# A change to a kernel

A Trainium2 kernel in Tile. Each change is traced through the code before it is run; then its result is given, and at the end why.

## The inputs

From the reference program:

~~~python
D_MODEL = 1024
BATCH = 1
SEQ = 256
DEPTH = 2
DEC_BATCH = 1
DEC_SEQ = 32
PAST_LEN = 256
CHUNK = 64
N_META = 16
WINDOW = 128
WINDOW_CHUNKS = WINDOW // CHUNK
SWA_CACHE = min(WINDOW, PAST_LEN)
ATTN_HEADS = 8
ATTN_KV_HEADS = 2
HEAD_DIM = 64
GROUP = ATTN_HEADS // ATTN_KV_HEADS
ATTN_SCALE = HEAD_DIM ** -0.5
RET_HEADS = 8
RET_DK = 64
RET_DV = 64
ATTN_WIDTH = ATTN_HEADS * HEAD_DIM
KV_WIDTH = ATTN_KV_HEADS * HEAD_DIM
RET_QK_WIDTH = RET_HEADS * RET_DK
RET_V_WIDTH = RET_HEADS * RET_DV
MIX_WIDTH = ATTN_WIDTH + RET_V_WIDTH
IN_WIDTH = ATTN_WIDTH + 2 * KV_WIDTH + 2 * RET_QK_WIDTH + 2 * RET_V_WIDTH
SPLIT_POINTS = (ATTN_WIDTH,
                ATTN_WIDTH + KV_WIDTH,
                ATTN_WIDTH + 2 * KV_WIDTH,
                ATTN_WIDTH + 2 * KV_WIDTH + RET_QK_WIDTH,
                ATTN_WIDTH + 2 * KV_WIDTH + 2 * RET_QK_WIDTH,
                ATTN_WIDTH + 2 * KV_WIDTH + 2 * RET_QK_WIDTH + RET_V_WIDTH)
D_FF = 2816
ROPE_BASE = 10000.0
def setup_inputs(seed: int = 0) -> dict:
    key = jax.random.key(seed)
    ks = jax.random.split(key, 20)
    def nrm(k, shape, scale):
        return scale * jax.random.normal(k, shape, jnp.float32)
    def gain(k, shape):
        return 1.0 + 0.1 * jax.random.normal(k, shape, jnp.float32)
    return {
        'x_prompt': nrm(ks[0], (BATCH, SEQ, D_MODEL), 1.0),
        'x_sample': nrm(ks[1], (DEC_BATCH, DEC_SEQ, D_MODEL), 1.0),
        'cache_swa_k': nrm(ks[2], (DEPTH, DEC_BATCH, SWA_CACHE, ATTN_KV_HEADS, HEAD_DIM), 1.0),
        'cache_swa_v': nrm(ks[3], (DEPTH, DEC_BATCH, SWA_CACHE, ATTN_KV_HEADS, HEAD_DIM), 1.0),
        'state_ret': nrm(ks[4], (DEPTH, DEC_BATCH, RET_HEADS, RET_DK, RET_DV), 1.0),
        'meta_tokens': nrm(ks[5], (N_META, D_MODEL), 1.0),
        'w_in': nrm(ks[6], (DEPTH, D_MODEL, IN_WIDTH), D_MODEL ** -0.5),
        'w_out': nrm(ks[7], (DEPTH, MIX_WIDTH, D_MODEL), MIX_WIDTH ** -0.5),
        'attn_sinks': nrm(ks[8], (DEPTH, ATTN_HEADS), 0.5),
        'ffn1_w_in': nrm(ks[9], (DEPTH, D_MODEL, 2 * D_FF), D_MODEL ** -0.5),
        'ffn1_w_out': nrm(ks[10], (DEPTH, D_FF, D_MODEL), D_FF ** -0.5),
        'ffn2_w_in': nrm(ks[11], (DEPTH, D_MODEL, 2 * D_FF), D_MODEL ** -0.5),
        'ffn2_w_out': nrm(ks[12], (DEPTH, D_FF, D_MODEL), D_FF ** -0.5),
        'norm_ffn1_pre': gain(ks[13], (DEPTH, D_MODEL)),
        'norm_ffn1_post': gain(ks[14], (DEPTH, D_MODEL)),
        'norm_mix_pre': gain(ks[15], (DEPTH, D_MODEL)),
        'norm_mix_post': gain(ks[16], (DEPTH, D_MODEL)),
        'norm_ffn2_pre': gain(ks[17], (DEPTH, D_MODEL)),
        'norm_ffn2_post': gain(ks[18], (DEPTH, D_MODEL)),
        'final_norm': gain(ks[19], (D_MODEL,)),
    }
def setup_inputs(seed=0):
    import zlib
    import numpy as np
    out = dict(_drawn_inputs(seed))
    spreads = {}
    factors = {'attn_sinks': 8.0}
    for name, (base, spread) in spreads.items():
        noise = np.random.default_rng([zlib.crc32(name.encode()), seed]).standard_normal(out[name].shape)
        drawn = base * np.exp(spread * noise) if base else spread * noise
        out[name] = __import__('jax').numpy.asarray(drawn.astype(out[name].dtype))
    for name, factor in factors.items():
        out[name] = (out[name] * factor).astype(out[name].dtype)
    return out
~~~

## The kernel

This version passes the check below. Parts that the changes do not touch are left out, as marked.

~~~python
from contextlib import ExitStack
import numpy as np
import concourse.bass as bass
import concourse.tile as tile
from concourse import mybir
from concourse._compat import with_exitstack
F32 = mybir.dt.float32
F32R = mybir.dt.float32r
ACTF = mybir.ActivationFunctionType
ALU = mybir.AluOpType
AXX = mybir.AxisListType.X
P = 128
DM = 1024
KD = DM // P
DEPTH = 2
NMETA = 16
SEQ = 256
DEC = 32
CH = 64
N = NMETA + SEQ + DEC
SA = NMETA + SEQ
DFF = 2816
KF = DFF // P
INW = 2816
H = 8
HD = 64
TEND = SEQ + CH
EPS = 1e-6
TT = ((0, 128), (128, 128), (256, 48))
C_RK, C_RQ, C_RV, C_Q, C_K, C_G = 1280, 768, 1792, 0, 512, 2304
WIN = {1: (0, 80), 2: (0, 144), 3: (16, 208), 4: (80, 272)}
VP = {"E": (0, 80), "F": (80, 144), "G": (16, 144), "I": (144, 272), "S": (272, 304)}
PIECES = {1: (("E", 80),), 2: (("E", 80), ("F", 64)), 3: (("G", 128), ("I", 64)), 4: (("F", 64), ("I", 128))}
BUFS = 10
AHEAD = 8
RAWS = 4
def shape_tables():
    pos = np.concatenate([np.arange(CH - NMETA, TEND), np.arange(DEC)]).astype(np.float64)
    f = 10000.0 ** (-np.arange(HD // 2, dtype=np.float64) / (HD // 2))
    fr = np.tile(f, 4)
# ... lines 41 to 49 left out
    same = ((key >= 256) & (key < SA) & (qi < SA)) | ((key >= SA) & (qi >= SA))
# ... lines 51 to 70 left out
def tile_hybrid_step(ctx, tc, I, O):
    nc = tc.nc
    PE, ACT, DVE, POOL, SP = nc.tensor, nc.scalar, nc.vector, nc.gpsimd, nc.sync
    const = ctx.enter_context(tc.tile_pool(name="const", bufs=1))
    wp = ctx.enter_context(tc.tile_pool(name="wp", bufs=1))
    ap = ctx.enter_context(tc.tile_pool(name="ap", bufs=1))
    ps = ctx.enter_context(tc.tile_pool(name="ps", bufs=8, space=bass.MemoryType.PSUM))
    ctx.enter_context(tc.manual_schedule())
    def bank():
        return ps.tile([P, 512], F32, tag="bk", name="bk")
    chunks = []
    def ch_ffn_in(w):
        v = w.rearrange("(k p) (s c) -> p k s c", p=P, s=2)
        for g in range(KF // 2):
            for kk in range(KD // 2):
                chunks.append((v[:, 2 * kk:2 * kk + 2, :, g * 256:(g + 1) * 256], dict(k=2, s=2)))
    def ch_cols(w, c0, nk):
        v = w.rearrange("(k p) c -> p k c", p=P)
        for kk in range(nk // 2):
            chunks.append((v[:, 2 * kk:2 * kk + 2, c0:c0 + 512], dict(k=2)))
    def ch_pair(w, c0):
        v = w.rearrange("(k p) c -> p k c", p=P)
        for kk in range(KD // 4):
            chunks.append((v[:, 4 * kk:4 * kk + 4, c0:c0 + 256], dict(k=4)))
    def ch_qkv(w):
        v = w[:, 0:1024].rearrange("(k p) (s c) -> p k s c", p=P, s=2)
        for kk in range(KD // 2):
            chunks.append((v[:, 2 * kk:2 * kk + 2, :, 0:256], dict(k=2, s=2)))
    for l in range(DEPTH):
        ch_ffn_in(I["ffn1_w_in"][l])
        ch_cols(I["ffn1_w_out"][l], 0, KF)
        ch_cols(I["ffn1_w_out"][l], 512, KF)
        ch_qkv(I["w_in"][l])
        for c0 in (C_Q + 256, C_RK, C_RQ, C_RV, C_RK + 256, C_RQ + 256, C_RV + 256, C_G, C_G + 256):
            ch_pair(I["w_in"][l], c0)
        ch_cols(I["w_out"][l], 0, KD)
        ch_cols(I["w_out"][l], 512, KD)
        ch_ffn_in(I["ffn2_w_in"][l])
        ch_cols(I["ffn2_w_out"][l], 0, KF)
        ch_cols(I["ffn2_w_out"][l], 512, KF)
    raws, split = {}, {}
    st = {"dma": 0, "split": 0, "use": 0, "free": 0, "hold": False, "ramp": 0}
    def load_to(c):
        while st["dma"] < min(c, len(chunks)):
            src, dims = chunks[st["dma"]]
            r = wp.tile([P, 1024], F32, tag="raw", bufs=RAWS, name="raw")
            if "s" in dims:
                v = r.rearrange("p (k s c) -> p k s c", **dims)
                for s in range(2):
                    SP.dma_start(out=v[:, :, s], in_=src[:, :, s])
            else:
                SP.dma_start(out=r.rearrange("p (k c) -> p k c", **dims), in_=src)
            raws[st["dma"]] = r
            st["dma"] += 1
    def split_one():
        i = st["split"]
        load_to(i // 2 + 1)
        r = raws[i // 2][:, (i % 2) * 512:(i % 2) * 512 + 512]
        hi = wp.tile([P, 512], F32R, tag="hi", bufs=BUFS, name="hi")
        lo = wp.tile([P, 512], F32R, tag="lo", bufs=BUFS, name="lo")
        ACT.activation(out=hi, in_=r, func=ACTF.Copy)
        DVE.tensor_tensor(out=lo, in0=r, in1=hi.bitcast(F32), op=ALU.subtract)
        split[i] = (hi, lo)
        if i % 2:
            raws.pop(i // 2)
        st["split"] += 1
        load_to((i + 1) // 2 + RAWS)
    def advance(most=2):
        while most and st["split"] < min(st["free"] + AHEAD, 2 * len(chunks)) and not st["hold"]:
            split_one()
            most -= 1
    def piece():
        i = st["use"]
        st["use"] += 1
        while st["split"] <= i:
            split_one()
        return split.pop(i)
    threads = {"a": [], "r": []}
    clock = [0.0]
    later = []
    A, R = threads["a"], threads["r"]
    popped = {"a": 0.0, "r": 0.0}
    def tick(ns):
        clock[0] += ns
        advance()
        while later and later[0][0] <= clock[0]:
            later.pop(0)[1]()
        for nm, q in threads.items():
            if q and clock[0] - popped[nm] >= q[0][1]:
                fn, gap = q.pop(0)
                popped[nm] = clock[0]
                fn()
    def flush():
        while later:
            later.pop(0)[1]()
        while threads["a"] or threads["r"]:
            for q in threads.values():
                if q:
                    q.pop(0)[0]()
    def mm3(out, w, c, xh, xl, first, last):
        hi, lo = w
        a, b = hi[:, c * P:(c + 1) * P], lo[:, c * P:(c + 1) * P]
        PE.matmul(out=out, lhsT=a, rhs=xh, start=first, stop=False)
        PE.matmul(out=out, lhsT=b, rhs=xh, start=False, stop=False)
        PE.matmul(out=out, lhsT=a, rhs=xl, start=False, stop=last)
    def group4(nk, xh, xl, n, order, done):
        bk = [bank() for _ in range(4)]
        for k in range(nk - 4):
            w = piece()
            for m in range(4):
                mm3(bk[m][:, :n], w, m, xh(k), xl(k), k == 0, False)
            st["free"] += 1
            tick(1550)
        ws = [piece() for _ in range(4)]
        for i, m in enumerate(order):
            for j in range(4):
                k = nk - 4 + j
                mm3(bk[m][:, :n], ws[j], m, xh(k), xl(k), k == 0, k == nk - 1)
            done(m, bk)
            if i == 3:
                st["free"] += 4
            tick(1550)
        return bk
    def group2(xh, xl, n, done):
        bk = [bank() for _ in range(2)]
        for k in range(4):
            if k % 2 == 0:
                w = piece()
            for m in range(2):
                mm3(bk[m][:, :n], w, (k % 2) * 2 + m, xh(k), xl(k), k == 0, False)
            st["free"] += k % 2
            tick(775)
        ws = [piece() for _ in range(2)]
        for m in range(2):
            for k in range(4, 8):
                mm3(bk[m][:, :n], ws[(k - 4) // 2], (k % 2) * 2 + m, xh(k), xl(k), False, k == 7)
                if k == 5:
                    tick(775)
            done(m, bk)
            if m == 1:
                st["free"] += 2
            tick(775)
    def cload(name, shape, eng=ACT):
        t = const.tile(shape, F32, name="c_" + name)
        eng.dma_start(out=t, in_=I[name])
        return t
    xtok = []
    load_to(1)
    ident = cload("ident", [P, P])
    with tc.tile_pool(name="xin", bufs=1, reuse_waits="tile") as xin:
        for t, (t0, tn) in enumerate(TT):
            xt = xin.tile([P, DM], F32, name=f"xt{t}")
            if t == 0:
                ACT.dma_start(out=xt[0:NMETA], in_=I["meta_tokens"])
                ACT.dma_start(out=xt[NMETA:P], in_=I["x_prompt"][0, 0:P - NMETA])
            elif t == 1:
                ACT.dma_start(out=xt, in_=I["x_prompt"][0, P - NMETA:2 * P - NMETA])
            else:
                ACT.dma_start(out=xt[0:NMETA], in_=I["x_prompt"][0, 2 * P - NMETA:SEQ])
                ACT.dma_start(out=xt[NMETA:tn], in_=I["x_sample"][0])
            xtok.append(xt)
        load_to(4)
        gr = xin.tile([P, P], F32, name="gr")
        gnames = ["norm_ffn1_pre", "norm_ffn1_post", "norm_mix_pre", "norm_mix_post", "norm_ffn2_pre", "norm_ffn2_post"]
        for i, nm in enumerate(gnames):
            POOL.dma_start(out=gr[16 * i:16 * i + 16], in_=I[nm].rearrange("l (k p) -> (l k) p", p=P))
        ones = const.tile([P, P], F32, name="ones")
        DVE.memset(ones, 1.0)
        epst = const.tile([P, 1], F32, name="epst")
        DVE.memset(epst, EPS)
        gcol = const.tile([P, 96], F32, name="gcol")
        x = ap.tile([P, KD, N], F32, tag="x", name="x")
# ... lines 243 to 260 left out
    def gain(i, l, k):
        c = 16 * i + 8 * l + k
        return gcol[:, c:c + 1]
    rot = cload("rot", [P, 2, N], POOL)
    kdec = cload("kdec", [P, 4, H], POOL)
    gqt = cload("gq", [P, 4, DEC], POOL)
    fin = cload("fin", [P, 8], POOL)
    blk = cload("blk", [P, P], POOL)
    sinkp = const.tile([P, DEPTH, 4], F32, name="sinkp")
    sinks = const.tile([P, DEPTH, 2], F32, name="sinks")
    sinkm = const.tile([P, 2], F32, name="sinkm")
    sk = I["attn_sinks"]
    def sink_ap(off, dims):
        return bass.AP(tensor=sk.tensor, offset=off, ap=dims)
    for par in range(2):
        POOL.dma_start(out=sinkp[64 * par:64 * par + 64], in_=sink_ap(par, [[0, 64], [8, DEPTH], [2, 4]]))
    for b, h0 in enumerate((0, 2, 1, 3)):
        POOL.dma_start(out=sinks[32 * b:32 * b + 32], in_=sink_ap(h0, [[0, 32], [8, DEPTH], [4, 2]]))
        POOL.dma_start(out=sinkm[16 * b:16 * b + 16], in_=sink_ap(h0, [[0, 16], [4, 2]]))
    nsinkp = const.tile([P, DEPTH, 4], F32, name="nsinkp")
    nsinks = const.tile([P, DEPTH, 2], F32, name="nsinks")
    nsinkm = const.tile([P, 2], F32, name="nsinkm")
    def new_act():
        return [ap.tile([P, 4, N], F32R, tag="act", bufs=4, name="act") for _ in range(4)]
    def act_hi(k, ua, pre):
        ACT.activation(out=ua[k // 4][:, k % 4, T0:], in_=x[:, k, T0:], func=ACTF.Copy, scale=gain(*pre, k))
    def act_lo(k, ua, pre):
        DVE.scalar_tensor_tensor(out=ua[2 + k // 4][:, k % 4, T0:], in0=x[:, k, T0:], scalar=gain(*pre, k),
                                 in1=ua[k // 4][:, k % 4, T0:].bitcast(F32), op0=ALU.mult, op1=ALU.subtract)
    def stat_sq(k, acc):
        sq = ap.tile([P, N], F32, tag="sq", bufs=2, name="sq")
        ACT.activation(out=sq[:, T0:], in_=x[:, k, T0:], func=ACTF.Square)
        if k == 0:
            POOL.tensor_copy(acc[:, T0:], sq[:, T0:])
        else:
            POOL.tensor_tensor(out=acc[:, T0:], in0=acc[:, T0:], in1=sq[:, T0:], op=ALU.add)
    def small(name, tag=None, bufs=1):
        return ap.tile([P, N], F32, tag=tag or name, bufs=bufs, name=name)
    def pre_norm(pre, prev):
        ua = new_act()
        acc = small("acc")
        rb = small("rb")
        for k in range(KD + 1):
            if k < KD:
                if prev:
                    prev.step(k)
                act_hi(k, ua, pre)
            if k:
                act_lo(k - 1, ua, pre)
                stat_sq(k - 1, acc)
        st["hold"] = True
        def stats():
            b = bank()
            PE.matmul(out=b[:, T0:N], lhsT=ones, rhs=acc[:, T0:], start=True, stop=True)
            sd = small("sd")
            if prev is None:
                ACT.activation(out=sd[:, T0:], in_=b[:, T0:N], func=ACTF.Sqrt, scale=1.0 / DM, bias=epst)
            else:
                DVE.scalar_tensor_tensor(out=sd[:, T0:], in0=b[:, T0:N], scalar=1.0 / DM, in1=prev.se[:, T0:], op0=ALU.mult,
                                         op1=ALU.add)
                ACT.activation(out=sd[:, T0:], in_=sd[:, T0:], func=ACTF.Sqrt)
            DVE.reciprocal(out=rb[:, T0:], in_=sd[:, T0:])
            st["hold"] = False
        return (lambda k: ua[k // 4][:, k % 4, T0:]), (lambda k: ua[2 + k // 4][:, k % 4, T0:]), rb, stats
    T0 = 0
    class Post:
        def __init__(self, post):
            self.post = post
            self.yg = ap.tile([P, 4, N], F32, tag="act", bufs=4, name="yg")
            self.acc = small("acc")
            self.b2 = None
            self.last = None
        def done0(self, m, bk):
            y = bk[m][:, :N - T0]
            sq = ap.tile([P, N], F32, tag="sq", bufs=2, name="sq")
            ACT.activation(out=sq[:, T0:], in_=y, func=ACTF.Square)
            DVE.tensor_scalar(out=self.yg[:, m, T0:], in0=y, scalar1=gain(*self.post, m), scalar2=None, op0=ALU.mult)
            if m == 0:
                POOL.tensor_copy(self.acc[:, T0:], sq[:, T0:])
            else:
                POOL.tensor_tensor(out=self.acc[:, T0:], in0=self.acc[:, T0:], in1=sq[:, T0:], op=ALU.add)
        def done1(self, m, bk):
            self.bk = bk
            y = bk[m][:, :N - T0]
            sq = ap.tile([P, N], F32, tag="sq", bufs=2, name="sq")
            ACT.activation(out=sq[:, T0:], in_=y, func=ACTF.Square)
            if m < 3:
                POOL.tensor_tensor(out=self.acc[:, T0:], in0=self.acc[:, T0:], in1=sq[:, T0:], op=ALU.add)
            else:
                self.last = sq
        def finish(self):
            b = bank()
            PE.matmul(out=b[:, T0:N], lhsT=ones, rhs=self.acc[:, T0:], start=True, stop=False)
            PE.matmul(out=b[:, T0:N], lhsT=ones, rhs=self.last[:, T0:], start=False, stop=True)
            s = small("s")
            se = small("se")
            ACT.activation(out=s[:, T0:], in_=b[:, T0:N], func=ACTF.Sqrt, scale=1.0 / DM, bias=epst)
            self.s, self.se = s, se
        def step(self, k):
            DVE.tensor_tensor(out=x[:, k, T0:], in0=x[:, k, T0:], in1=self.s[:, T0:], op=ALU.mult)
            if k < 4:
                DVE.tensor_tensor(out=x[:, k, T0:], in0=x[:, k, T0:], in1=self.yg[:, k, T0:], op=ALU.add)
            else:
                DVE.scalar_tensor_tensor(out=x[:, k, T0:], in0=self.bk[k - 4][:, :N - T0], scalar=gain(*self.post, k),
                                         in1=x[:, k, T0:], op0=ALU.mult, op1=ALU.add)
            if k == KD - 1:
                ACT.activation(out=self.se[:, T0:], in_=self.s[:, T0:], func=ACTF.Square, scale=EPS ** 0.5)
        def unscale(self):
            rs = small("rs")
            DVE.reciprocal(out=rs[:, T0:], in_=self.s[:, T0:])
            for k in range(KD):
                POOL.tensor_tensor(out=x[:, k, T0:], in0=x[:, k, T0:], in1=rs[:, T0:], op=ALU.mult)
    def ffn(pre, post, prev, last=False):
        xh, xl, rb, stats = pre_norm(pre, prev)
        n = N - T0
        with tc.tile_pool(name="ffn", bufs=1, reuse_waits="tile") as fp:
            hh = [fp.tile([P, N], F32R, name=f"hh{j}") for j in range(KF)]
            hl = [fp.tile([P, N], F32R, name=f"hl{j}") for j in range(KF)]
            state = {}
            def pair(g, j, bk):
                a = 2 * g + j
                tg = fp.tile([P, N], F32, tag="tg", bufs=2, name="tg")
                sg = fp.tile([P, N], F32, tag="sg", bufs=2, name="sg")
                tu = fp.tile([P, N], F32, tag="tu", bufs=2, name="tu")
                DVE.tensor_tensor(out=tg[:, T0:], in0=bk[j][:, :n], in1=rb[:, T0:], op=ALU.mult)
                ACT.activation(out=sg[:, T0:], in_=tg[:, T0:], func=ACTF.Silu)
                DVE.tensor_tensor(out=tu[:, T0:], in0=bk[2 + j][:, :n], in1=rb[:, T0:], op=ALU.mult)
                DVE.tensor_tensor(out=tu[:, T0:], in0=tu[:, T0:], in1=sg[:, T0:], op=ALU.mult)
                ACT.activation(out=hh[a][:, T0:], in_=tu[:, T0:], func=ACTF.Copy)
                DVE.tensor_tensor(out=hl[a][:, T0:], in0=tu[:, T0:], in1=hh[a][:, T0:].bitcast(F32), op=ALU.subtract)
            held = []
            def done(g):
                def f(m, bk):
                    if g == 0:
                        if m >= 2:
                            held.append((g, m - 2, bk))
                    elif m >= 2:
                        for h in held:
                            pair(*h)
                        held.clear()
                        pair(g, m - 2, bk)
                return f
            for g in range(KF // 2):
                if g == 1:
                    stats()
                    if prev:
                        prev.unscale()
                group4(KD, xh, xl, n, (0, 2, 1, 3), done(g))
            p = Post(post)
            hx, lx = (lambda k: hh[k][:, T0:]), (lambda k: hl[k][:, T0:])
            group4(KF, hx, lx, n, range(4), p.done0)
            ACT.preload_act_table(ACTF.Sqrt)
            group4(KF, hx, lx, n, range(4), p.done1)
            if not last:
                p.finish()
        return p
    def mixer(l, prev):
        nonlocal T0
        lastl = l == DEPTH - 1
        xh, xl, rb, stats = pre_norm((2, l), prev)
        with tc.tile_pool(name="mix", bufs=1, reuse_waits="tile") as mp:
            def tl(name, shape, dt=F32, tag=None, bufs=1):
                return mp.tile(shape, dt, tag=tag or name, bufs=bufs, name=name)
# ... lines 424 to 434 left out
            qs = tl("qs", [P, 2, 2, 2, DEC])
            POOL.memset(qr, 0.0)
            POOL.memset(qb, 0.0)
            POOL.memset(qs, 0.0)
            qm = None
            if not lastl:
                qm = tl("qm", [P, 2, 2, 2, NMETA])
                POOL.memset(qm, 0.0)
            at = [tl(f"at{i}", [P, 496]) for i in range(3)]
            for a in at:
                POOL.memset(a[:, SA:N], 0.0)
            kr = tl("kr", [P, 4, N])
            vt = tl("vt", [P, 3, 4 * P])
# ... lines 448 to 457 left out
            def rot_tables():
                DVE.tensor_tensor(out=cr, in0=rot, in1=rb.rearrange("p (o t) -> p o t", o=1).to_broadcast([P, 2, N]),
                                  op=ALU.mult)
# ... lines 461 to 471 left out
                def add():
                    if dst is kr:
                        DVE.tensor_tensor(out=kr[:, 2 * i:2 * i + 2], in0=t1, in1=t3, op=ALU.add)
                    else:
                        for par in range(2):
                            s = slice(64 * par, 64 * par + 64)
                            DVE.tensor_tensor(out=qr[s, 2 * i:2 * i + 2, par], in0=t1[s], in1=t3[s], op=ALU.add)
                return add
            held = {}
            def done_rot(i, dst):
                def f(m, bk):
                    if m == 1:
                        later.append((clock[0] + 3100, rotate(bk, i, dst)))
                return f
            def k_state(p):
                c = {}
                def tr():
                    b = bank()
                    for t, o in enumerate((0, P, N - P)):
                        PE.transpose(out=b[:, t * P:(t + 1) * P], in_=kr[:, p, o:o + P], identity=ident)
                    k2 = tl("k2", [P, 4, P], bufs=2)
                    c["k2"] = k2
                    v4 = lambda a: a.rearrange("p t (h d) -> p t h d", h=2)
                    src = b[:, 0:3 * P].rearrange("p (t c) -> p t c", t=3)
                    def kx(i0, i1):
                        return kdec[:, i0:i1, 2 * p:2 * p + 2].rearrange("p t (h o) -> p t h o", o=1).to_broadcast(
                            [P, i1 - i0, 2, HD])
                    DVE.tensor_tensor(out=v4(k2[:, 0:3]), in0=v4(src), in1=kx(0, 3), op=ALU.mult)
                    DVE.tensor_tensor(out=v4(k2[:, 3:4]), in0=v4(src[:, 2:3]), in1=kx(3, 4), op=ALU.mult)
                def mm():
                    b = bank()
                    k2 = c["k2"]
                    for t in range(3):
                        PE.matmul(out=b[:, 0:P], lhsT=k2[:, t], rhs=vt[:, t, p * P:(p + 1) * P], start=t == 0, stop=t == 2)
                    PE.matmul(out=b[:, P:2 * P], lhsT=k2[:, 3], rhs=vt[:, 2, p * P:(p + 1) * P], start=True, stop=True)
                    for par in range(2):
                        s = slice(64 * par, 64 * par + 64)
                        DVE.tensor_copy(stt[s, 0, p], b[s, 64 * par:64 * par + 64])
                        DVE.scalar_tensor_tensor(out=stt[s, 1, p], in0=s0[s, p], scalar=fin[s, 4 + p:5 + p],
                                                 in1=b[s, P + 64 * par:P + 64 * par + 64], op0=ALU.mult, op1=ALU.add)
                return tr, mm
            def state_out():
# ... lines 514 to 520 left out
                for q in range(4):
                    o = q ^ 1
                    SP.dma_start(out=sc[32 * q:32 * q + 32], in_=sb[32 * o:32 * o + 32])
                POOL.tensor_tensor(out=sa, in0=sa, in1=sc, op=ALU.add)
                for w, o in enumerate(("prompt_ret", "sample_ret")):
                    POOL.dma_start(out=O[o][l, 0].rearrange("(q two) d e -> (two d) q e", two=2), in_=sa[:, w])
            def done_rv(i):
                def f(m, bk):
                    zr = tl("zr", [P, N], bufs=2)
                    p = 2 * i + m
                    DVE.tensor_tensor(out=zr, in0=bk[m][:, :N], in1=rb, op=ALU.mult)
                    def tr():
                        b = bank()
                        for t, o in enumerate((0, P, N - P)):
                            PE.transpose(out=b[:, t * P:(t + 1) * P], in_=zr[:, o:o + P], identity=ident)
                        ACT.activation(out=vt[:, :, p * P:(p + 1) * P],
                                       in_=b[:, 0:3 * P].rearrange("p (t c) -> p t c", t=3), func=ACTF.Copy)
                    R.append((tr, 775))
                    if m == 1:
                        queue_ret(i)
                return f
            def ret_scores(h):
                p, par = divmod(h, 2)
                b = bank()
                q = qr[:, p, par]
                PE.matmul(out=b[:, 0:SA], lhsT=kr[:, p, 0:P], rhs=q[:, 0:SA], start=True, stop=True)
                PE.matmul(out=b[:, SA:320], lhsT=kr[:, p, N - P:N], rhs=q[:, 256:N], start=True, stop=True)
                PE.matmul(out=b[:, 320:464], lhsT=kr[:, p, P:2 * P], rhs=q[:, P:SA], start=True, stop=True)
                a = at[h % 3]
                DVE.tensor_tensor(out=a[:, 0:SA], in0=b[:, 0:SA], in1=dec[:, h, 48:320], op=ALU.mult)
                DVE.tensor_tensor(out=a[:, N:496], in0=b[:, SA:464], in1=dec[:, h, 0:192], op=ALU.mult)
            oba = {}
            osb = tl("osb", [P, 4, N])
            def ret_out(h):
# ... lines 555 to 559 left out
                c = slice(h * HD, h * HD + HD)
                PE.matmul(out=o[:, 0:N], lhsT=vt[:, 0, c], rhs=a[:, 0:N], start=True, stop=False)
                PE.matmul(out=o[:, P:SA], lhsT=vt[:, 1, c], rhs=a[:, 352:496], start=False, stop=False)
                PE.matmul(out=o[:, 256:N], lhsT=vt[:, 2, c], rhs=a[:, N:352], start=False, stop=False)
                PE.matmul(out=o[:, SA:N], lhsT=s0[:, p], rhs=qg[:, p, par], start=False, stop=True)
                if par == 1:
                    ACT.activation(out=osb[:, p], in_=oba[p][:, 0:N], func=ACTF.Copy)
            def queue_ret(i):
                def g():
                    pr = slice(2 * i, 2 * i + 2)
                    DVE.tensor_tensor(out=qg[:, pr], in0=qr[:, pr, :, SA:N],
                                      in1=gqt[:, pr].rearrange("p q (o t) -> p q o t", o=1).to_broadcast([P, 2, 2, DEC]),
                                      op=ALU.mult)
                    ret_scores(4 * i)
                R.append((g, 0))
                for h in range(4 * i + 1, 4 * i + 5):
                    if h < 4 * i + 4:
                        R.append((lambda h=h: ret_scores(h), 0))
                    R.append((lambda h=h: ret_out(h - 1), 0))
                    if h % 2:
                        kst = k_state(h // 2)
                    else:
                        R.append((lambda h=h: norm(h // 2 - 1), 0))
                    R.append((kst[1 - h % 2], 0))
                if i == 1:
                    R.append((state_out, 0))
            def norm(p):
                o = osb[:, p]
                sq = ap.tile([P, N], F32, tag="sq", bufs=2, name="sq")
                ACT.activation(out=sq, in_=o, func=ACTF.Square)
                b = bank()
                PE.matmul(out=b[:, 0:N], lhsT=blk, rhs=sq, start=True, stop=True)
                sd = tl("gsd", [P, N], bufs=2)
                ACT.activation(out=sd, in_=b[:, 0:N], func=ACTF.Sqrt, scale=1.0 / HD, bias=epst)
                DVE.reciprocal(out=sd, in_=sd)
                POOL.tensor_tensor(out=o, in0=o, in1=sd, op=ALU.mult)
            def done_kv(m, bk):
                if m == 0:
# ... lines 598 to 605 left out
                    def tr():
# ... lines 607 to 615 left out
                        DVE.tensor_copy(kc, b[:, 2 * P:4 * P].rearrange("p (g c) -> p g c", g=2))
                        POOL.dma_start(out=O["prompt_swa_k"][l, 0].rearrange("t g d -> t (g d)"), in_=kt[:, 0])
                        POOL.dma_start(out=O["sample_swa_k"][l, 0, P - DEC:P].rearrange("t g d -> t (g d)"), in_=kt[0:DEC, 1])
                    A.append((tr, 775))
                else:
                    zv = tl("zv", [P, N])
                    DVE.tensor_tensor(out=zv, in0=bk[1][:, :N], in1=rb, op=ALU.mult)
                    def tr():
                        b = bank()
                        b2 = bank()
                        for i, nm in enumerate(VP):
# ... lines 627 to 630 left out
                                DVE.tensor_copy(vpc[nm][0:e - a], dst)
                            else:
                                ACT.activation(out=vpc[nm][0:e - a], in_=dst, func=ACTF.Copy)
                        POOL.dma_start(out=O["prompt_swa_v"][l, 0].rearrange("t g d -> t (g d)"), in_=vpc["I"])
                        POOL.dma_start(out=O["sample_swa_v"][l, 0, P - DEC:P].rearrange("t g d -> t (g d)"), in_=vpc["S"][0:DEC])
                    A.append((tr, 775))
            def done_q(g):
                def f(m, bk):
                    y = bk[m]
                    for par in range(2):
                        s = slice(64 * par, 64 * par + 64)
                        DVE.tensor_tensor(out=qb[s, g, m, :, par], in0=y[s, NMETA:SA].rearrange("p (c t) -> p c t", c=4),
                                          in1=rb[s, NMETA:SA].rearrange("p (c t) -> p c t", c=4), op=ALU.mult)
                        DVE.tensor_tensor(out=qs[s, g, par, m], in0=y[s, SA:N], in1=rb[s, SA:N], op=ALU.mult)
                        if qm is not None:
                            DVE.tensor_tensor(out=qm[s, g, par, m], in0=y[s, 0:NMETA], in1=rb[s, 0:NMETA], op=ALU.mult)
                    if m == 1:
                        queue_attn(g)
                return f
            def softmax(S, rows, nk, nb, sink, nsink):
                pt = tl("pt", [P, 2, 192], bufs=2)
                sm = tl("sm", [P, 8, 2], bufs=4)
                r = slice(0, rows)
                mx, nm, es, dn, rd = (sm[r, i, 0:nb] for i in range(5))
                DVE.tensor_reduce(out=mx, in_=S, axis=AXX, op=ALU.max)
                DVE.scalar_tensor_tensor(out=nm, in0=mx, scalar=-0.125, in1=nsink, op0=ALU.mult, op1=ALU.min)
                DVE.tensor_tensor(out=es, in0=nm, in1=sink, op=ALU.add)
                for j in range(nb):
                    ACT.activation(out=pt[r, j, 0:nk], in_=S[:, j], func=ACTF.Exp, scale=0.125, bias=nm[:, j:j + 1],
                                   accum_out=dn[:, j:j + 1])
                ACT.activation(out=es, in_=es, func=ACTF.Exp)
                def norm():
                    DVE.tensor_tensor(out=dn, in0=dn, in1=es, op=ALU.add)
                    DVE.reciprocal(out=rd, in_=dn)
                    for j in range(nb):
                        DVE.tensor_scalar(out=pt[r, j, 0:nk], in0=pt[r, j, 0:nk], scalar1=rd[:, j:j + 1], scalar2=None,
                                          op0=ALU.mult)
                return pt, norm
            def attn_unit(g, c, obk):
                k0, k1 = WIN[c]
                nk = k1 - k0
                e = {}
                def scores():
                    b = bank()
                    v = b.rearrange("p (j n) -> p j n", j=2)
                    for j in range(2):
                        PE.matmul(out=v[:, j, 0:nk], lhsT=qb[:, g, j, c - 1].rearrange("p a t -> p (a t)"), rhs=kd[:, g, k0:k1],
                                  start=True, stop=True)
                    e["pt"], e["norm"] = softmax(v[:, :, 0:nk], P, nk, 2, sinkP[:, 2 * g:2 * g + 2], ia[0][:, 2 * g:2 * g + 2])
                def trans():
                    e["norm"]()
# ... lines 682 to 684 left out
                    for i, (nm, n) in enumerate(PIECES[c]):
                        for j in range(2):
                            PE.transpose(out=b[0:n, (2 * i + j) * P:(2 * i + j + 1) * P], in_=e["pt"][:, j, o:o + n],
                                         identity=ident)
                        src = b[0:n, 2 * i * P:(2 * i + 2) * P].rearrange("p (j t) -> p j t", j=2)
# ... lines 690 to 695 left out
                def pv():
                    if c == 1:
                        obk.append(bank())
                    ob = obk[0].rearrange("p (j t) -> p j t", j=2)
                    np_ = len(PIECES[c])
                    for i, (nm, n) in enumerate(PIECES[c]):
                        for par in range(2):
# ... lines 703 to 710 left out
            def side_unit(q, n, t0, sink, nsink, meta):
                e = {}
                rows = 4 * n
                nk = NMETA if meta else P + DEC
                def scores():
                    b = bank()
                    v = b.rearrange("p (g n) -> p g n", g=2)
                    for g in range(2):
                        w = q[:, g].rearrange("p a b t -> p (a b t)")
                        if meta:
                            PE.matmul(out=v[0:rows, g, 0:nk], lhsT=w, rhs=kd[:, g, 0:NMETA], start=True, stop=True)
                        else:
                            PE.matmul(out=v[0:rows, g, 0:P], lhsT=w, rhs=kc[:, g], start=True, stop=True)
                            PE.matmul(out=v[0:rows, g, P:nk], lhsT=w, rhs=kd[:, g, SA:N], start=True, stop=True)
                    e["pt"], e["norm"] = softmax(v[0:rows, :, 0:nk], rows, nk, 2, sink, nsink)
                def trans():
                    e["norm"]()
                    b = bank()
                    pT = tl("pT", [P, 2, 2, P], bufs=2)
                    pcs = ((0, NMETA),) if meta else ((0, P), (P, DEC))
                    for i, (o, m) in enumerate(pcs):
                        for g in range(2):
                            PE.transpose(out=b[0:m, (2 * i + g) * P:(2 * i + g) * P + rows], in_=e["pt"][0:rows, g, o:o + m],
                                         identity=ident[0:rows, 0:rows])
                        DVE.tensor_copy(pT[0:m, i, :, 0:rows],
                                        b[0:m, 2 * i * P:(2 * i + 2) * P].rearrange("p (g t) -> p g t", g=2)[:, :, 0:rows])
                    e["pT"], e["pcs"] = pT, pcs
                def pv():
                    ob = bank()[:, 0:4 * n].rearrange("p (j t) -> p j t", j=4)
                    pcs = e["pcs"]
                    for g in range(2):
                        for par in range(2):
                            for i, (o, m) in enumerate(pcs):
                                src = vpc["E"] if meta else (cv.rearrange("p g d -> p (g d)") if i == 0 else vpc["S"])
                                PE.matmul(out=ob[64 * par:64 * par + 64, 2 * g:2 * g + 2],
                                          lhsT=src[0:m, g * HD:g * HD + HD],
                                          rhs=e["pT"][0:m, i, g, 2 * n * par:2 * n * par + 2 * n], start=i == 0,
                                          stop=i == len(pcs) - 1)
                    dh, dl = mh[0][:, :, t0:t0 + n], ml[0][:, :, t0:t0 + n]
                    ACT.activation(out=dh, in_=ob, func=ACTF.Copy)
                    DVE.tensor_tensor(out=dl, in0=ob, in1=dh.bitcast(F32), op=ALU.subtract)
                return scores, trans, pv
            def queue_attn(g):
                obk = []
                us = [attn_unit(g, c, obk) for c in (1, 2, 3, 4)]
                if g == 1:
                    us.append(side_unit(qs, DEC, SA, sinkS, ia[1], False))
                    if qm is not None:
                        us.append(side_unit(qm, NMETA, 0, sinkm[0:64], nsinkm[0:64], True))
                n = len(us)
                for i in range(n + 2):
                    if i < n:
                        A.append((us[i][0], 0))
                    if 1 <= i <= n:
                        A.append((us[i - 1][1], 0))
                    if i >= 2:
                        A.append((us[i - 2][2], 0))
            zgs = []
            def done_g(i):
                def f(m, bk):
                    if m == 0:
                        zgs.append(tl("zg", [P, 2, N], tag="t1", bufs=2))
                    DVE.tensor_tensor(out=zgs[i][:, m, T0:], in0=bk[m][:, :N - T0], in1=rb[:, T0:], op=ALU.mult)
                return f
            def gate_out():
                mh[1] = ap.tile([P, 4, N], F32R, tag="act", bufs=4, name="act")
                ml[1] = ap.tile([P, 4, N], F32R, tag="act", bufs=4, name="act")
                for p in range(4):
                    zg, o = zgs[p // 2][:, p % 2, T0:], osb[:, p, T0:]
                    ACT.activation(out=zg, in_=zg, func=ACTF.Silu)
                    DVE.tensor_tensor(out=o, in0=o, in1=zg, op=ALU.mult)
                    ACT.activation(out=mh[1][:, p, T0:], in_=o, func=ACTF.Copy)
                    DVE.tensor_tensor(out=ml[1][:, p, T0:], in0=o, in1=mh[1][:, p, T0:].bitcast(F32), op=ALU.subtract)
            if l == 0:
                for a, b_ in ((nsinkp, sinkp), (nsinks, sinks), (nsinkm[0:64], sinkm[0:64])):
                    DVE.tensor_scalar(out=a, in0=b_, scalar1=-1.0, scalar2=None, op0=ALU.mult)
            first = group4(KD, xh, xl, N, (2, 3, 0, 1), lambda m, bk: None)
            stats()
            done_kv(0, first[2:])
# ... lines 790 to 793 left out
            prev.unscale()
            group2(xh, xl, N, done_q(1))
            for i in range(2):
                group2(xh, xl, N, done_rot(i, kr))
                group2(xh, xl, N, done_rot(i, qr))
                group2(xh, xl, N, done_rv(i))
            if lastl:
                T0 = NMETA
            n = N - T0
            group2(xh, xl, n, done_g(0))
            group2(xh, xl, n, done_g(1))
            flush()
            gate_out()
            p = Post((3, l))
            ox, lx = (lambda k: mh[k // 4][:, k % 4, T0:]), (lambda k: ml[k // 4][:, k % 4, T0:])
            group4(KD, ox, lx, n, range(4), p.done0)
            ACT.preload_act_table(ACTF.Sqrt)
            group4(KD, ox, lx, n, range(4), p.done1)
            p.finish()
        return p
    for l in range(DEPTH):
        for nm in "kv":
            POOL.dma_start(out=O["sample_swa_" + nm][l, 0, 0:P - DEC], in_=I["cache_swa_" + nm][l, 0, DEC:P])
    prev = None
    for l in range(DEPTH):
# ... lines 819 to 823 left out
    with tc.tile_pool(name="fin", bufs=1, reuse_waits="tile") as fp:
        gf = fp.tile([P, DM], F32, name="gf")
        POOL.dma_start(out=gf, in_=bass.AP(tensor=I["final_norm"].tensor, offset=0, ap=[[0, P], [1, DM]]))
        acc = small("acc")
        for k in range(KD):
            p.step(k)
            stat_sq(k, acc)
        b = bank()
        PE.matmul(out=b[:, T0:N], lhsT=ones, rhs=acc[:, T0:], start=True, stop=True)
        ms = small("rb")
        DVE.scalar_tensor_tensor(out=ms[:, T0:], in0=b[:, T0:N], scalar=1.0 / DM, in1=p.se[:, T0:], op0=ALU.mult, op1=ALU.add)
        sd = small("sd")
        ACT.activation(out=sd[:, T0:], in_=ms[:, T0:], func=ACTF.Sqrt)
        DVE.reciprocal(out=sd[:, T0:], in_=sd[:, T0:])
        for k in range(KD):
            DVE.tensor_tensor(out=x[:, k, T0:], in0=x[:, k, T0:], in1=sd[:, T0:], op=ALU.mult)
        for t, (t0, tn) in enumerate(((NMETA, P), (NMETA + P, P), (SA, DEC))):
            yo = fp.tile([P, DM], F32, tag="yo", bufs=2, name="yo")
# ... lines 842 to 849 left out
_INS = ["x_prompt", "x_sample", "cache_swa_k", "cache_swa_v", "state_ret", "meta_tokens", "w_in", "w_out", "attn_sinks",
        "ffn1_w_in", "ffn1_w_out", "ffn2_w_in", "ffn2_w_out", "norm_ffn1_pre", "norm_ffn1_post", "norm_mix_pre",
        "norm_mix_post", "norm_ffn2_pre", "norm_ffn2_post", "final_norm"]
_OUTS = [("y_prompt", (1, 256, 1024)), ("y_sample", (1, 32, 1024)), ("prompt_swa_k", (2, 1, 128, 2, 64)),
         ("prompt_swa_v", (2, 1, 128, 2, 64)), ("prompt_ret", (2, 1, 8, 64, 64)), ("sample_swa_k", (2, 1, 128, 2, 64)),
         ("sample_swa_v", (2, 1, 128, 2, 64)), ("sample_ret", (2, 1, 8, 64, 64))]
def kernel(**inputs):
    import concourse.bacc as _bacc
    import concourse.tile as _tile
    from concourse.bass_utils import run_bass_kernel_spmd as _run
    nc = _bacc.Bacc("TRN2", target_bir_lowering=False, num_devices=1)
    arrays, I, O = {}, {}, {}
    given = {name: np.ascontiguousarray(inputs[name]) for name in _INS}
    given.update(shape_tables())
    for name, a in given.items():
        arrays[f"in_{name}_dram"] = a
        I[name] = nc.dram_tensor(f"in_{name}_dram", a.shape, mybir.dt.from_np(a.dtype), kind="ExternalInput").ap()
    for i, (name, shape) in enumerate(_OUTS):
        O[name] = nc.dram_tensor(f"out_{i}_dram", shape, F32, kind="ExternalOutput").ap()
    with _tile.TileContext(nc) as tc:
        tile_hybrid_step(tc, I, O)
    r = _run(nc, [arrays], core_ids=[0])
    return tuple(r.results[0][f"out_{i}_dram"] for i in range(len(_OUTS)))
~~~

## The check

Each version is built for the chip and then run in the instruction-level simulator with its race detector on. The run must end, and the outputs must be finite and agree with the reference within bounds. A version can fail by a data race, a semaphore race, a deadlock, NaN or inf, wrong values, a read of memory that it has not written, or a refusal by the build. The simulator fills memory that was never written with NaN and refuses most reads of bytes that still belong to an earlier tile. Tile gives a tile its slot at its first write; tiles of one tag take their slots in the order in which the code first writes them, while other ready work may be reordered; a deadlock over slots is found when the kernel is built.

## Change 1, to the kernel above

~~~diff
--- before.py
+++ after.py
@@ -109,7 +109,7 @@
         ch_cols(I["ffn2_w_out"][l], 0, KF)
         ch_cols(I["ffn2_w_out"][l], 512, KF)
     raws, split = {}, {}
-    st = {"dma": 0, "split": 0, "use": 0, "free": 0, "hold": False, "ramp": 0}
+    st = {"dma": 0, "split": 0, "use": 0, "free": 0, "cap": 1 << 30, "ramp": 0}
     def load_to(c):
         while st["dma"] < min(c, len(chunks)):
             src, dims = chunks[st["dma"]]
@@ -136,7 +136,7 @@
         st["split"] += 1
         load_to((i + 1) // 2 + RAWS)
     def advance(most=2):
-        while most and st["split"] < min(st["free"] + AHEAD, 2 * len(chunks)) and not st["hold"]:
+        while most and st["split"] < min(st["free"] + AHEAD, 2 * len(chunks)) and st["split"] < st["cap"]:
             split_one()
             most -= 1
     def piece():
@@ -175,40 +175,37 @@
         PE.matmul(out=out, lhsT=a, rhs=xl, start=False, stop=last)
     def group4(nk, xh, xl, n, order, done):
         bk = [bank() for _ in range(4)]
-        for k in range(nk - 4):
+        for k in range(nk - 2):
             w = piece()
             for m in range(4):
                 mm3(bk[m][:, :n], w, m, xh(k), xl(k), k == 0, False)
             st["free"] += 1
             tick(1550)
-        ws = [piece() for _ in range(4)]
+        ws = [piece() for _ in range(2)]
         for i, m in enumerate(order):
-            for j in range(4):
-                k = nk - 4 + j
+            for j in range(2):
+                k = nk - 2 + j
                 mm3(bk[m][:, :n], ws[j], m, xh(k), xl(k), k == 0, k == nk - 1)
             done(m, bk)
             if i == 3:
-                st["free"] += 4
-            tick(1550)
+                st["free"] += 2
+            tick(775)
         return bk
     def group2(xh, xl, n, done):
         bk = [bank() for _ in range(2)]
-        for k in range(4):
+        for k in range(6):
             if k % 2 == 0:
                 w = piece()
             for m in range(2):
                 mm3(bk[m][:, :n], w, (k % 2) * 2 + m, xh(k), xl(k), k == 0, False)
             st["free"] += k % 2
             tick(775)
-        ws = [piece() for _ in range(2)]
+        w = piece()
         for m in range(2):
-            for k in range(4, 8):
-                mm3(bk[m][:, :n], ws[(k - 4) // 2], (k % 2) * 2 + m, xh(k), xl(k), False, k == 7)
-                if k == 5:
-                    tick(775)
+            for k in range(6, 8):
+                mm3(bk[m][:, :n], w, (k % 2) * 2 + m, xh(k), xl(k), False, k == 7)
             done(m, bk)
-            if m == 1:
-                st["free"] += 2
+            st["free"] += m
             tick(775)
     def cload(name, shape, eng=ACT):
         t = const.tile(shape, F32, name="c_" + name)
@@ -308,7 +305,7 @@
             if k:
                 act_lo(k - 1, ua, pre)
                 stat_sq(k - 1, acc)
-        st["hold"] = True
+        st["cap"] = st["use"] + 12
         def stats():
             b = bank()
             PE.matmul(out=b[:, T0:N], lhsT=ones, rhs=acc[:, T0:], start=True, stop=True)
@@ -320,7 +317,7 @@
                                          op1=ALU.add)
                 ACT.activation(out=sd[:, T0:], in_=sd[:, T0:], func=ACTF.Sqrt)
             DVE.reciprocal(out=rb[:, T0:], in_=sd[:, T0:])
-            st["hold"] = False
+            st["cap"] = 1 << 30
         return (lambda k: ua[k // 4][:, k % 4, T0:]), (lambda k: ua[2 + k // 4][:, k % 4, T0:]), rb, stats
     T0 = 0
     class Post:
@@ -357,7 +354,11 @@
             ACT.activation(out=s[:, T0:], in_=b[:, T0:N], func=ACTF.Sqrt, scale=1.0 / DM, bias=epst)
             self.s, self.se = s, se
         def step(self, k):
-            DVE.tensor_tensor(out=x[:, k, T0:], in0=x[:, k, T0:], in1=self.s[:, T0:], op=ALU.mult)
+            if k == 0:
+                for j in range(4, KD):
+                    POOL.tensor_tensor(out=x[:, j, T0:], in0=x[:, j, T0:], in1=self.s[:, T0:], op=ALU.mult)
+            if k < 4:
+                DVE.tensor_tensor(out=x[:, k, T0:], in0=x[:, k, T0:], in1=self.s[:, T0:], op=ALU.mult)
             if k < 4:
                 DVE.tensor_tensor(out=x[:, k, T0:], in0=x[:, k, T0:], in1=self.yg[:, k, T0:], op=ALU.add)
             else:
@@ -758,13 +759,13 @@
                     if qm is not None:
                         us.append(side_unit(qm, NMETA, 0, sinkm[0:64], nsinkm[0:64], True))
                 n = len(us)
-                for i in range(n + 2):
+                for i in range(n + 3):
                     if i < n:
                         A.append((us[i][0], 0))
-                    if 1 <= i <= n:
-                        A.append((us[i - 1][1], 0))
-                    if i >= 2:
-                        A.append((us[i - 2][2], 0))
+                    if 2 <= i < n + 2:
+                        A.append((us[i - 2][1], 0))
+                    if i >= 3:
+                        A.append((us[i - 3][2], 0))
             zgs = []
             def done_g(i):
                 def f(m, bk):
~~~

### Trace

1. The diff, hunk by hunk.
- `st`: `hold` becomes `cap`.
- `advance`: the gate becomes `st["split"] < st["cap"]`; it touches tags `raw`, `hi` and `lo`.
- `group4`: the main loop runs `nk - 2` pieces and the tail holds 2; four banks of `bk`; tail ticks are 775.
- `group2`: six k steps in the main loop and a tail of one piece; two banks.
- `pre_norm`/`stats`: the cap is `use + 12`, then lifted.
- `Post.step`: at k = 0, POOL multiplies x[4..7] by `s`; DVE multiplies only x[0..3].
- `queue_attn`: `trans` lags `scores` by two and `pv` by three; tags `pt` (2), `sm` (4), `pT` (2), `bk` (8).

2. Piece slots. Does `advance` overrun the 10 `hi`/`lo` slots? Split i reuses the slot of i-10. The bound is `st["free"] + AHEAD`, so i-10 is at most free-3, a piece whose matmuls are already issued. The forced path in `piece()` reaches only use, and `ws` holds 2 pieces beyond free. The removed hold becomes a cap that limits further. With 8 pieces in the first group, at most 4 more are split before `stats()`. Closed by the `min(st["free"] + AHEAD, ...)` term.

3. `group4` by hand, nk = 8. The main loop runs k = 0..5, start set at k = 0 only, free += 1 each. Then `ws` holds k = 6, 7; for each m in `order`, j = 0 gives k = 6 and j = 1 gives k = 7 with stop. Each bank sees k = 0..7 once. free gains 6 + 2 = 8, equal to use. For nk = 22 the main loop is 0..19 and the tail 20, 21: 22 in all. Each m has its own bank, so no start flag clears another group's bits. Values are unchanged.

4. `group2` by hand. Pieces are taken at k = 0, 2, 4 and once for the tail: 4 in all, which matches `ch_pair`'s 2 chunks of two pieces each. For `(k % 2) * 2 + m`, k = 6 gives columns 0, 1 and k = 7 gives 2, 3. free gains at k = 1, 3, 5 and at m = 1: 4. Ticks: 6 + 2 = 8, as before (4 + 4). `done(1)` still comes after the 7th tick, so the `later` entry at `clock[0] + 3100` keeps its distance to the next group. `done(0)` comes one tick later; `done_rv` appends its `tr` then, still before the m = 1 `tr` and `queue_ret`. FIFO order in `R` keeps `vt` written before use. No fault here.

5. `step` on POOL. x and `s` are SBUF tiles, so no operand is in PSUM, which the Trainium skill's PSUM page says GpSimd cannot touch. x[4..7] is multiplied once, at k = 0; then at k = 4..7 the DVE `scalar_tensor_tensor` adds the bank term. That read after write crosses engines, and Tile sees both accesses on x. `se` at k = 7 still reads `s`. All callers run k from 0, so no x[j] misses its product. `s` has one slot and was written in `finish` before. Values hold.

6. `queue_attn` by hand, g = 0, n = 4. i = 0: scores0. i = 1: scores1. i = 2: scores2, trans0. i = 3: scores3, trans1, pv0. i = 4: trans2, pv1. i = 5: trans3, pv2. i = 6: pv3. The range n + 3 = 7 covers all units, each `pv` after its own `trans`. `obk` is appended in pv of c = 1, the first pv.

7. `pT`: trans0, trans1, pv0, trans2. When trans2 writes the third pT, pv0 is already issued, so 2 slots are enough. `sm`: scores3 is the fourth tile and trans0 is issued before it; with 4 slots this also holds.

8. `pt`: does a third tile fit in 2 slots? `softmax` allocates `tl("pt", [P, 2, 192], bufs=2)`, first written by `ACT.activation(out=pt[r, j, 0:nk], ... Exp ...)`. scores0 takes slot 0, scores1 slot 1, and scores2 needs slot 0 again. Its last users are in trans0: `norm`'s DVE scaling of pt and `PE.transpose(... in_=e["pt"][:, j, o:o + n] ...)`. In the old order trans0 stood before scores2. Now scores2 stands before trans0, so three pt tiles are live with two slots. The Exp of scores2 must wait for work written after it.

9. Is that wait only a delay? ACT's Exp(2) waits for PE transposes of pt0, which wait for DVE norm0. Within the pair alone, the DVE ops of scores2 (`tensor_reduce`, `nm`, `es`) do not need Exp(2), so engine queues kept in written order could still get through. What matters is the work issued between.

10. `tick` pops one `A` entry per call, and runs `advance()` before it. `split_one` puts `ACT.activation(out=hi...)` on ACT, then `DVE.tensor_tensor(out=lo, ... in1=hi...)` on DVE. If a split lies between a blocked Exp and the matching trans, then DVE lo waits ACT hi, ACT hi is behind Exp, Exp waits for PE transposes, those wait for DVE norm, and norm is behind lo. With the engine queues kept in written order, this is a cycle.

11. Does a split fall there? In `group2` free rises every second tick, so steady splitting comes on alternate ticks. scores2/trans0 and scores3/trans1 are neighbouring ticks of one parity (a+2/a+3 and a+4/a+5), which may or may not catch a split. For g = 1, n is 5 or 6: scores0 at b, scores2 at b+2, trans0 b+3, scores3 b+4, trans1 b+5, pv0 b+6, scores4 b+7, trans2 b+8. scores4 needs pt2's slot, released by trans2. b+8 has the parity opposite to b+3 and b+5, so one of those gaps holds a split. The kr, qr and rv groups supply more than enough ticks before `flush()`.

12. Could the builder reorder around it? The kernel enters `tc.manual_schedule()`, and its whole clock and thread machinery places instructions by hand, so written order is taken as the engine order. If ready work were moved past the blocked Exp, the cycle would open; that is the remaining doubt. A stale read is less likely, because the slot is not handed over until its accessors finish.

13. Left-out lines of `attn_unit` hold part of `trans`, but the transposes of `e["pt"]` are printed, so the late release does not hang on them.

14. Weighing: steps 2 to 5 and 7 close. Step 8 is on every path through the first mixer layer, and step 11 turns it into a cycle among ACT, DVE and PE over the two `pt` slots. The forecast is a deadlock, most likely found at the build.

Verdict before the run: it deadlocks (chance of passing: 10 in 100).

### Result

The version deadlocked.

~~~text
DeadlockException: Deadlock detected!
Tile pt_3268 (needed by I-3273, InstActivation from kernel.py::660) is waiting for a slot of tag 'pt' (without tag= or offset=, a tile's tag is its name) of pool 'mix' (bufs=2); all of that tag's slots are held by pt_3228, pt_3251.
Tile raw_3334 (needed by I-3335, InstDMACopy from kernel.py::122) is waiting for a slot of tag 'raw' (without tag= or offset=, a tile's tag is its name) of pool 'wp' (bufs=4); all of that tag's slots are held by raw_3069, raw_3172, raw_3199, raw_3246.
If the tiles on a line above must be live at the same time, raise bufs= for their tag or give some of them another tag.
  line 870, in kernel: with _tile.TileContext(nc) as tc:
~~~

## Trying a fix

Step 8 found it: the tile that waits, pt_3268, is needed by the Exp I-3273, while pt_3228 and pt_3251 hold both slots (bufs=2). The raw_3334 line is a consequence. A third slot covers the lag of two; writing `trans` first would undo that lag.

~~~diff
--- before.py
+++ after.py
@@ -650,5 +650,5 @@
                 return f
             def softmax(S, rows, nk, nb, sink, nsink):
-                pt = tl("pt", [P, 2, 192], bufs=2)
+                pt = tl("pt", [P, 2, 192], bufs=3)
                 sm = tl("sm", [P, 8, 2], bufs=4)
                 r = slice(0, rows)
~~~

When scores(i) is written, only pt tiles i-2, i-1 and i are live, and trans(i-2) is written before scores(i+1), so three slots suffice for both values of g. Four `sm` and two `pT` slots cover their spans. The extra slot costs 2 * 192 * 4 = 1536 bytes per partition in pool `mix`. Left-out tiles prevent an exact space total; that, and a fault hidden in the later bank use, are the remaining risks, both modest. Chance of passing: 85 in 100.

The patched version was refused by the build.

~~~text
ValueError: Not enough space for pool "mix" with 109.9375 kb per partition, max_allocated=0 in MemoryType.SB. There was 108.71875 kb per partition left
  Pool allocated at kernel.py:422
  line 871, in kernel: tile_hybrid_step(tc, I, O)
~~~

### A second try, on top of the first

The first cause stands, but its patch fell short: the build now refuses pool `mix` for space, so the run says nothing about the slots. `mix` asks for 109.9375 kb of 108.71875 kb left, 1.21875 kb or 1248 bytes too much. The third `pt` slot added 1536 bytes, and before it only 288 bytes were free. At least 1248 bytes must come from a tag with a slot to spare. `k2` has two slots of 4 * 128 * 4 = 2048 bytes. In `queue_ret`, odd h appends `tr` of a `k_state` and even h its `mm`, so `R` holds tr, mm, tr, mm, and each k2 is last read before the next is written. Dropping one `gsd` or `zr` slot would free only 1216 bytes.

~~~diff
--- before.py
+++ after.py
@@ -491,5 +491,5 @@
                     for t, o in enumerate((0, P, N - P)):
                         PE.transpose(out=b[:, t * P:(t + 1) * P], in_=kr[:, p, o:o + P], identity=ident)
-                    k2 = tl("k2", [P, 4, P], bufs=2)
+                    k2 = tl("k2", [P, 4, P], bufs=1)
                     c["k2"] = k2
                     v4 = lambda a: a.rearrange("p t (h d) -> p t h d", h=2)
~~~

Pool `mix` falls to 107.9375 kb, which fits in 108.71875 kb. One `k2` slot suffices, since `R` is first in, first out and each `tr` waits only for matmuls written before it. The three `pt` slots still cover the lag of two. What remains is a left-out tile that shares tag `k2`, which is unlikely, or a later fault in the banks that the build has not reached yet. Chance of passing: 86 in 100.

The patched version passed the check.

The run confirms that three `pt` and one `k2` slots build, fit and pass; the `pt` hunk alone was refused for space, the `k2` hunk was not tested alone, and the patched version was not run on a chip. The patch cures the slot fault for the check and keeps the lag of two. It gives up the overlap of one unit's `k2` writes with the matmuls that read the previous one. "must come from a tag with a slot to spare" is too strong: sharing tags or smaller tiles could also free bytes.

## Why change 1 failed

The deciding rule is that a slot stays with its tile until the tile's last use, which is what the message reports. The written order on ACT and DVE, on which the cycle of step 10 rests, is the one that `tc.manual_schedule()` keeps. The message prints neither a split nor a unit, so that cycle remains the likely path, and the third scores of a group the likely place.

Before the change, `if 1 <= i <= n:` put each unit's `trans` before the scores two units later, so two `pt` slots were enough.

The second fault is one of space: a pool reserves every slot of every tag, so a slot added to one tag has to fit beside all the others.

On a chip. The build stops while the instructions are being ordered, so no program exists and nothing reaches a chip.

The trace in hindsight. The forecast of a deadlock was right. Step 8 decided it by counting the live `pt` tiles against the slots, and step 10 supplied a cycle through `split_one`. The line on `raw` fits that cycle but does not prove it. The doubt in step 12, that ready work might be moved past the blocked Exp, is settled: nothing opened the deadlock. Step 11's doubt whether the first group catches a split stays open, and step 9's claim that the pair alone could get through was not run. Step 13 rightly rested on the printed transposes. The trace counted slots but not the bytes that one more would take, and the first try hedged on that total; the patched version passed once `k2` gave up a slot.

To carry over. When a software pipeline's consumer stage is moved one step later, recount the live tiles of every tag passed between stages against `bufs`. Where the count is exceeded, look for work on in-order engines issued between the waiting write and the releasing read. Before adding a slot, count its bytes against what the pool has left, and look for a tag whose tiles are never live together.
